# A change to a kernel

A Trainium2 kernel in Tile. Each change is traced through the code before it is run; then its result is given, and at the end why.

## The inputs

From the reference program:

~~~python
D_MODEL = 1024
BATCH = 1
SEQ = 512
DEPTH = 2
A_HEADS = 4
A_HEAD_DIM = 128
D_A = A_HEADS * A_HEAD_DIM
CHUNK = 128
B_GROUPS = 4
D_B = D_MODEL - D_A
B_CONV = 3
D_IN_AB = 2 * D_A + 3 * D_B
D_RNN = D_MODEL
LRU_HEADS = 8
LRU_HEAD_DIM = D_RNN // LRU_HEADS
C_CONV = 4
LRU_C = 8.0
N_GROUPS = 4
EXPERTS_PER_GROUP = 8
N_EXPERTS = N_GROUPS * EXPERTS_PER_GROUP
TOP_K = 2
D_EXPERT = 512
MOE_BLOCK = 128
N_EVEN = (DEPTH + 1) // 2
N_ODD = DEPTH // 2
EPS = 1e-6
kernel_name = "hybrid_gmlp_shortconv_rglru_hmoe"
_drawn_inputs = setup_inputs
def setup_inputs(seed: int = 0) -> dict:
    key = jax.random.key(seed)
    ks = jax.random.split(key, 26)
    def nrm(k, shape, scale):
        return jax.random.normal(k, shape, jnp.float32) * scale
    a8 = jax.random.uniform(ks[17], (N_ODD, D_RNN), jnp.float32, 0.9, 0.999)
    a_base = a8 ** (1.0 / LRU_C)
    c_lambda = jnp.log(a_base) - jnp.log1p(-a_base)
    return {
        "x": nrm(ks[0], (BATCH, SEQ, D_MODEL), 1.0),
        "norm_mix_g": 1.0 + nrm(ks[1], (DEPTH, D_MODEL), 0.05),
        "norm_ffn_g": 1.0 + nrm(ks[2], (DEPTH, D_MODEL), 0.05),
        "norm_final_g": 1.0 + nrm(ks[3], (D_MODEL,), 0.05),
        "ab_w_in": nrm(ks[4], (N_EVEN, D_MODEL, D_IN_AB), D_MODEL ** -0.5),
        "a_ln_g": 1.0 + nrm(ks[5], (N_EVEN, D_A), 0.05),
        "a_ws": nrm(ks[6], (N_EVEN, A_HEADS, CHUNK, CHUNK), CHUNK ** -0.5),
        "a_ws_b": 1.0 + nrm(ks[7], (N_EVEN, A_HEADS, CHUNK), 0.1),
        "b_conv_w": nrm(ks[8], (N_EVEN, B_CONV, D_B), B_CONV ** -0.5),
        "ab_w_out": nrm(ks[9], (N_EVEN, D_A + D_B, D_MODEL), (D_A + D_B) ** -0.5),
        "c_w_in": nrm(ks[10], (N_ODD, D_MODEL, 2 * D_RNN), D_MODEL ** -0.5),
        "c_conv_w": nrm(ks[11], (N_ODD, C_CONV, D_RNN), C_CONV ** -0.5),
        "c_conv_b": nrm(ks[12], (N_ODD, D_RNN), 0.01),
        "c_w_a": nrm(ks[13], (N_ODD, LRU_HEADS, LRU_HEAD_DIM, LRU_HEAD_DIM), LRU_HEAD_DIM ** -0.5),
        "c_b_a": nrm(ks[14], (N_ODD, D_RNN), 0.01),
        "c_w_x": nrm(ks[15], (N_ODD, LRU_HEADS, LRU_HEAD_DIM, LRU_HEAD_DIM), LRU_HEAD_DIM ** -0.5),
        "c_b_x": nrm(ks[16], (N_ODD, D_RNN), 0.01),
        "c_lambda": c_lambda,
        "c_w_out": nrm(ks[18], (N_ODD, D_RNN, D_MODEL), D_RNN ** -0.5),
        "moe_w_rg": nrm(ks[19], (DEPTH, D_MODEL, N_GROUPS), D_MODEL ** -0.5),
        "moe_b_rg": nrm(ks[20], (DEPTH, N_GROUPS), 0.01),
        "moe_w_re": nrm(ks[21], (DEPTH, D_MODEL, N_EXPERTS), D_MODEL ** -0.5),
        "moe_b_re": nrm(ks[22], (DEPTH, N_EXPERTS), 0.01),
        "moe_w_gate": nrm(ks[23], (DEPTH, N_EXPERTS, D_MODEL, D_EXPERT), D_MODEL ** -0.5),
        "moe_w_up": nrm(ks[24], (DEPTH, N_EXPERTS, D_MODEL, D_EXPERT), D_MODEL ** -0.5),
        "moe_w_down": nrm(ks[25], (DEPTH, N_EXPERTS, D_EXPERT, D_MODEL), D_EXPERT ** -0.5),
    }
def setup_inputs(seed=0):
    import zlib
    import numpy as np
    out = dict(_drawn_inputs(seed))
    spreads = {}
    factors = {'c_b_a': 31.624, 'c_b_x': 8.0, 'moe_b_rg': 6.356, 'moe_b_re': 3.293}
    for name, (base, spread) in spreads.items():
        noise = np.random.default_rng([zlib.crc32(name.encode()), seed]).standard_normal(out[name].shape)
        drawn = base * np.exp(spread * noise) if base else spread * noise
        out[name] = __import__('jax').numpy.asarray(drawn.astype(out[name].dtype))
    for name, factor in factors.items():
        out[name] = (out[name] * factor).astype(out[name].dtype)
    return out
~~~

## The kernel

This version passes the check below. Parts that the changes do not touch are left out, as marked.

~~~python
from collections import deque
from contextlib import ExitStack
import concourse.bass as bass
import concourse.tile as tile
from concourse import mybir
from concourse._compat import with_exitstack
F32 = mybir.dt.float32
F32R = mybir.dt.float32r
BF = mybir.dt.bfloat16
I32 = mybir.dt.int32
U32 = mybir.dt.uint32
AF = mybir.ActivationFunctionType
OP = mybir.AluOpType
AX = mybir.AxisListType
ENG = mybir.EngineType
P = 128
T = 512
NT = 4
D = 1024
NJ = 8
NE = 32
CAP = 64
NPAIR = NE // 2
NQ = NPAIR // 2
NOV = 16
NPT = NPAIR + NOV // 2
EPS = 1e-6
RING = 10
AHEAD = 2
FIRST = (0, 4, 1, 5, 2, 3, 6, 7)
WAKE = (18, 7, 9, 5, 3, 16, 4)
BIG = 1.0e6
LOW = -3.0e38
@with_exitstack
def hybrid_trunk(ctx: ExitStack, tc: tile.TileContext, x, norm_mix_g, norm_ffn_g, norm_final_g,
# ... lines 36 to 40 left out
    V, A, G, TE, SY = nc.vector, nc.scalar, nc.gpsimd, nc.tensor, nc.sync
    cons = ctx.enter_context(tc.tile_pool(name="cons", bufs=1))
    ringp = ctx.enter_context(tc.tile_pool(name="ring", bufs=RING))
    big = ctx.enter_context(tc.tile_pool(name="big", bufs=1))
    ps = ctx.enter_context(tc.tile_pool(name="ps", bufs=1, space=bass.MemoryType.PSUM))
    ctx.enter_context(tc.manual_schedule())
    def bank(i, name, shape=(P, 512), dtype=F32):
        return ps.tile(list(shape), dtype, tag=f"b{i}", name=name)
    def f(ap):
        return ap.bitcast(F32)
    stream = []
    def units(kind, u, src, slot="w"):
        n = src.shape[1] * src.shape[2] // 2048
        k = src.shape[1] // n
        for i in range(n):
            stream.append((kind, u, src[:, i * k:(i + 1) * k, :], slot))
    def moe_stream(l):
        slots = ["D1"] + ["w"] * RING + ["Q", "X"] + (["D0", "D1"] + ["w"] * RING) * (NPAIR + 1)
        n = 0
        for i in range(NPAIR):
            parts = [(w, NJ, t) for w in (moe_w_gate, moe_w_up) for t in range(4)]
            if i == 0:
                parts = [parts[k] for k in FIRST]
            for w, k, t in parts + [(moe_w_down, 4, t) for t in range(4)]:
                rows_of_both = w[l, 2 * i:2 * i + 2].rearrange("e (p j) f -> p e j f", j=k)
                stream.append(("moe", i, rows_of_both[:, :, t * k // 4:(t + 1) * k // 4, :], slots[n]))
                n += 1
    Y0 = (4, 5, 6, 7, 0, 1, 2, 3)
    Y1 = tuple(range(NJ))
    def blocks_of(w):
        return w.rearrange("(j p) f -> p j f", p=P)
# ... lines 72 to 78 left out
    for u in (2, 3, 0, 1):
        units("wi1", u, c_w3[:, :, u * 512:(u + 1) * 512])
        if u == 2:
            stream.append(("wax", 0, [w[0].rearrange("h i j -> i h j") for w in (c_w_a, c_w_x)], "C1"))
    for u in range(2):
        units("wo1", u, c_o3[:, :, u * 512:(u + 1) * 512])
    moe_stream(1)
    ring, aside = deque(), deque()
    pos = [0, 0]
    stop_at = [len(stream)]
    free = {"w": RING, "D0": 0, "D1": 1, "Q": 0, "X": 0, "C1": 0}
    def prefetch():
        while pos[0] < stop_at[0] and free[stream[pos[0]][3]]:
            _, _, src, slot = stream[pos[0]]
            pos[0] += 1
            free[slot] -= 1
            pool = ringp if slot == "w" else big
            if isinstance(src, list):
                t = pool.tile([P, len(src), src[0].shape[1], src[0].shape[2]], F32, tag=slot, name="w")
                for i, part in enumerate(src):
                    SY.dma_start(t[:, i], part)
            else:
                t = pool.tile([P, *src.shape[1:]], F32, tag={"X": "C1"}.get(slot, slot), name="w")
                SY.dma_start(t, src)
            if slot == "C1":
                aside.append(t)
            else:
                ring.append((t, slot))
    def take(kind, u):
        while stream[pos[1]][3] == "C1":
            pos[1] += 1
        k, v, _, _ = stream[pos[1]]
        assert (k, v) == (kind, u), (k, v, kind, u)
        pos[1] += 1
        t, slot = ring.popleft()
        used.append(slot)
        return t
    used = deque()
    def done(n=1):
        for _ in range(n):
            free[used.popleft()] += 1
        prefetch()
    bg = deque()
    def later(fn, cost=0.6, must=True):
        bg.append((fn, cost, must))
    def pump(budget):
        while bg and budget > 0:
            fn, cost, _ = bg.popleft()
            fn()
            budget -= cost
    def flush():
        while any(must for _, _, must in bg):
            bg.popleft()[0]()
    def buf(k, shape, name, dtype=F32):
        return big.tile([P, *shape], dtype, tag=f"q{k}", name=name)
    def four(t, name, dtype=F32, tag="Q"):
        four = big.tile([P, 4, t], dtype, tag=tag, name=name)
        return [four[:, k] for k in range(4)]
    def wake(b, n):
        o = bank(b, "wake", (P, P))
        for _ in range(n):
            TE.matmul(o, ident, ident, start=True, stop=True)
    rows0 = big.tile([NJ, P], F32, tag="K", name="rows0")
    SY.dma_start(rows0, norm_mix_g[0].rearrange("(m p) -> m p", p=P))
    xin = [big.tile([P, 2, D], F32, tag=f"C{i}", name="xin") for i in range(2)]
    x_t = x[0].rearrange("(c p) d -> p c d", p=P)
    for c in range(NT):
        SY.dma_start(xin[c // 2][:, c % 2, :], x_t[:, c, :])
    rows = cons.tile([P, P], F32, name="rows")
    V.memset(rows, 0.0)
    vecs = [(0, b_conv_w[0].rearrange("k (m p) -> (k m) p", p=P)),
            (12, a_ln_g[0].rearrange("(m p) -> m p", p=P)),
            (120, a_ws_b[0]),
            (88, norm_mix_g[1].rearrange("(m p) -> m p", p=P)),
            (96, norm_ffn_g.rearrange("l (m p) -> (l m) p", p=P)),
            (16, c_conv_w[0].rearrange("k (m p) -> (k m) p", p=P)),
            (48, c_conv_b[0].rearrange("(m p) -> m p", p=P)),
            (56, c_b_a[0].rearrange("(m p) -> m p", p=P)),
            (64, c_b_x[0].rearrange("(m p) -> m p", p=P)),
            (72, c_lambda[0].rearrange("(m p) -> m p", p=P)),
            (112, norm_final_g.rearrange("(m p) -> m p", p=P))]
    ji = big.tile([P, P], I32, tag="t21", name="ji")
    G.iota(ji, pattern=[[1, P]], base=0, channel_multiplier=-1)
    iota = cons.tile([P, 256], F32, name="iota")
    G.iota(iota, pattern=[[1, 256]], base=0, channel_multiplier=0, allow_small_or_imprecise_dtypes=True)
    pidx = cons.tile([P, NPT], F32, name="pidx")
    G.iota(pidx, pattern=[[P, NPT]], base=0, channel_multiplier=1, allow_small_or_imprecise_dtypes=True)
    prow = cons.tile([P, NPT + 1], F32, name="prow")
    G.iota(prow, pattern=[[P, NPT + 1]], base=0, channel_multiplier=0, allow_small_or_imprecise_dtypes=True)
    ident = cons.tile([P, P], F32, name="ident")
    V.tensor_scalar(ident, ji, 0.0, None, op0=OP.is_equal)
    one = cons.tile([P, 1], F32, name="one")
    V.memset(one, 1.0)
    dummy = cons.tile([P, 1], F32, name="dummy")
    def warm(func):
        A.activation(dummy, one, func)
    warm(AF.Sqrt)
    gcol = cons.tile([P, 2, NJ], F32, name="gcol")
    ws = big.tile([P, NT, P], F32, tag="t20", name="ws")
    wr = cons.tile([P, 2, NJ, 36], F32, name="wr")
    upper = cons.tile([P, P], BF, name="upper")
    ones = cons.tile([P, P], BF, name="ones")
    e64 = cons.tile([P, NE], BF, name="e64")
    lim = cons.tile([P, NE], F32, name="lim")
    rank4 = cons.tile([P, 4], F32, name="rank4")
    cols = cons.tile([P, P], F32, name="cols")
    bw = big.tile([P, NT, P], F32, tag="sm1", name="bw")
    wst = big.tile([P, NT, P], F32, tag="sm2", name="wst")
    lc = cons.tile([P, 2, 8], F32, name="lc")
    half = cons.tile([P, 16], F32, name="half")
    prefetch()
    for r, src in vecs:
        SY.dma_start(rows[r:r + src.shape[0], :], src)
    SY.dma_start(rows[124:126, 0:32], moe_b_re)
    SY.dma_start(rows[124:126, 32:36], moe_b_rg)
    SY.dma_start(ws, a_ws[0].rearrange("h t s -> t h s"))
    for l in range(2):
        SY.dma_start(wr[:, l, :, 0:32], blocks_of(moe_w_re[l]))
        SY.dma_start(wr[:, l, :, 32:36], blocks_of(moe_w_rg[l]))
    SY.dma_start(gcol, norm_ffn_g.rearrange("l (p j) -> p l j", j=NJ))
    def late_constants():
        G.affine_select(ws, ws, pattern=[[0, NT], [-1, P]], compare_op=OP.is_ge, fill=0.0, base=0,
                        channel_multiplier=1)
        V.tensor_scalar(upper, ji, 0.0, None, op0=OP.is_gt)
        V.memset(ones, 1.0)
        V.tensor_scalar(e64, iota[:, 0:NE], float(CAP), ident[:, 0:1], op0=OP.mult, op1=OP.mult)
        V.tensor_scalar(lim, iota[:, 0:NE], float(CAP), float(CAP), op0=OP.mult, op1=OP.add)
        V.tensor_scalar(rank4, iota[:, 0:4], -1.0, 4.0, op0=OP.mult, op1=OP.add)
# ... lines 207 to 222 left out
    def lambda_constants(part):
        if part == 0:
            lam["q"] = big.tile([P, 6, 8], F32, tag="lam", name="q")
        ab, ex, w, w2, acc, lo = (lam["q"][:, k] for k in range(6))
        v = cols[:, 72:80]
        if part == 0:
            V.tensor_scalar(ab, v, -1.0, None, op0=OP.mult)
            V.tensor_tensor(ab, ab, v, op=OP.min)
            A.activation(ex, ab, AF.Exp)
            warm(AF.Silu)
            V.tensor_scalar(half, cols[:, 56:72], 0.5, None, op0=OP.mult)
        elif part == 1:
            V.tensor_scalar(w, ex, 2.0, None, op0=OP.add)
            V.reciprocal(w, w)
# ... lines 237 to 239 left out
            for k in (15, 13, 11):
                V.scalar_tensor_tensor(acc, acc, 1.0 / k, w2, op0=OP.add, op1=OP.mult)
        else:
            for k in (9, 7, 5, 3):
                V.scalar_tensor_tensor(acc, acc, 1.0 / k, w2, op0=OP.add, op1=OP.mult)
            V.scalar_tensor_tensor(acc, acc, 1.0, w, op0=OP.add, op1=OP.mult)
            V.tensor_scalar(lo, v, 0.0, -2.0, op0=OP.min, op1=OP.mult)
            V.scalar_tensor_tensor(lc[:, 0], acc, 4.0, lo, op0=OP.mult, op1=OP.add)
            V.tensor_scalar(lc[:, 1], lc[:, 0], -2.0, None, op0=OP.mult)
    xT = big.tile([P, NJ, T], F32, tag="xres", name="xT")
    def gain_row(r, b0, tag):
        g = big.tile([P, D], F32, tag=tag, name="gain")
        for s in range(2):
            pg = bank(b0 + s, f"pg{s}")
            for i in range(4):
                TE.matmul(pg[:, i * P:(i + 1) * P],
                          ident[:, r + 4 * s + i:r + 4 * s + i + 1].to_broadcast([P, P]), rows,
                          start=True, stop=True)
            A.copy(g[:, s * 512:(s + 1) * 512], pg)
        return g
    def rstd_of(ss, n=NT):
        ms = big.tile([P, 3, n], F32, tag="ms", name="ms", bufs=4)
        V.tensor_scalar(ms[:, 0], ss, 1.0 / D, EPS, op0=OP.mult, op1=OP.add)
        return rsqrt(ms)
    def rsqrt(ms):
        y, t = ms[:, 2], ms[:, 1]
        A.activation(t, ms[:, 0], AF.Sqrt)
        V.reciprocal(y, t)
        V.tensor_tensor(t, y, y, op=OP.mult)
        V.scalar_tensor_tensor(t, t, -0.5, ms[:, 0], op0=OP.mult, op1=OP.mult)
        V.scalar_tensor_tensor(y, t, 1.5, y, op0=OP.add, op1=OP.mult)
        return y
    def square_sums(o, sq, first, last, chunks=range(NT)):
        for c in chunks:
            TE.matmul(o[:, c:c + 1], sq[:, c * P:(c + 1) * P], one, start=first and c == 0,
                      stop=last and c == NT - 1)
    class Normed:
        def __init__(self, rstd, gains, b):
            self.hh = big.tile([P, NJ, T], F32R, tag="A", name="hh")
            self.hl = big.tile([P, NJ, T], F32R, tag="B", name="hl")
            self.gains = gains
            self.row = bank(b, "prow")
            for c in range(NT):
                TE.transpose(self.row[:, c * P:(c + 1) * P], rstd[:, c:c + 1].to_broadcast([P, P]), ident)
            self.h = {}
        def make(self, j):
            if j < NJ:
                h = self.h[j] = buf(j % 2, (T,), "h")
                for o in (h,) if j else (self.hh[:, 0, :], h):
                    V.scalar_tensor_tensor(o, xT[:, j, :], self.gains[:, j:j + 1], self.row, op0=OP.mult, op1=OP.mult)
                if j:
                    A.copy(self.hh[:, j, :], h)
            if j:
                V.tensor_tensor(self.hl[:, j - 1, :], self.h[j - 1], f(self.hh)[:, j - 1, :], op=OP.subtract)
        def begin(self):
            wake(3, WAKE[4])
            self.make(0)
            self.make(1)
            for j in range(2, NJ + 1):
                later(lambda j=j: self.make(j), 2)
    def transposed_input():
        pt = bank(0, "pg0", (P, NJ))
        TE.transpose(pt, rows0, ident[0:NJ, 0:NJ])
        wake(7, WAKE[5])
        gains = cons.tile([P, NJ], F32, name="gains0")
        V.tensor_copy(gains, pt)
        ss = big.tile([P, NT], F32, tag="ss", name="ss")
        for c in range(NT):
            xc = xin[c // 2][:, c % 2, :]
            junk = big.tile([P, D], F32, tag="JK"[c % 2], name="junk")
            A.activation(junk, xc, AF.Square, accum_out=ss[:, c:c + 1])
            if c == NT - 1:
                rstd = rstd_of(ss)
            for s in range(2):
                pt = bank(1 + (2 * c + s) % 4, "pxt", (P, 4, P))
                for i in range(4):
                    TE.transpose(pt[:, i, :], xc[:, (4 * s + i) * P:(4 * s + i + 1) * P], ident)
                (A.copy if c == NT - 1 else V.tensor_copy)(xT[:, 4 * s:4 * s + 4, c * P:(c + 1) * P], pt)
        wake(7, WAKE[6])
        return Normed(rstd, gains, 5)
    par = [0]
    def split(w, lo):
        par[0] += 1
        shape = [P, *w.shape[1:]]
        wh = big.tile(shape, F32R, tag=f"w{par[0] % 2}", name="wh")
        wl = big.tile(shape, F32R, tag=f"w{par[0] % 2 + 2}", name="wl")
        A.copy(wh, w)
        lo.tensor_tensor(wl, w, f(wh), op=OP.subtract)
        return wh, wl
    first = {}
    def ahead(kind, u, lo=V):
        w = take(kind, u)
        first[kind, u] = w, split(w[:, 0, :], lo)
    def unit(kind, u, b0, step, budget=1.9, begin=lambda: None, lo=V, then=lambda: None):
        o = [bank(b0 + m, f"pu{m}") for m in range(4)]
        if (kind, u) not in first:
            ahead(kind, u, lo)
        w, nxt = first.pop((kind, u))
        begin()
        for j in range(NJ):
            wh, wl = nxt
            if j + 1 < NJ:
                if j % 4 == 3:
                    w = take(kind, u)
                nxt = split(w[:, (j + 1) % 4, :], lo)
            else:
                then()
            if j % 4 == 3:
                done()
            step(o, wh, wl, j, j == 0, j == NJ - 1)
            pump(budget)
        flush()
        return o
    def first_out(kind):
        w = take(kind, 0)
        first[kind, 0] = w, split(w[:, :, 0:P], V)
    def columns_of(n, low=1):
        def step(o, wh, wl, j, first, last):
            products = [(wh, n.hh), (wl, n.hh)]
            products.insert(low, (wh, n.hl))
            for i, (a, b) in enumerate(products):
                for m in range(4):
                    TE.matmul(o[m], a[:, m * P:(m + 1) * P], b[:, j, :], start=first and i == 0, stop=last and i == 2)
        return step
    def rows_of(n):
        def step(o, wh, wl, j, first, last):
            for i, (a, b) in enumerate(((n.hh, wh), (n.hl, wh), (n.hh, wl))):
                for c in range(NT):
                    TE.matmul(o[c], a[:, j, c * P:(c + 1) * P], b, start=first and i == 0, stop=last and i == 2)
        return step
    class Y:
        def __init__(self):
            self.parts = {}
        def part(self, tag, n, i):
            if tag not in self.parts:
                self.parts[tag] = big.tile([P, n, T], F32R, tag=tag, name="y")
            return self.parts[tag][:, i, :]
        def hi(self, j):
            return self.part(f"C{j // 4}", 4, j % 4)
        def lo(self, j):
            return self.part("D0", 4, j) if j < 4 else self.part("JK"[j // 2 - 2], 2, j % 2)
        def put(self, j, y, lo=V):
            A.copy(self.hi(j), y)
            lo.tensor_tensor(self.lo(j), y, f(self.hi(j)), op=OP.subtract)
    def mixer0():
        n = transposed_input()
        y = Y()
        step = columns_of(n)
        ahead("wi0", 3, G)
        o = unit("wi0", 3, 0, columns_of(n, 2), 2.0, n.begin, then=lambda: ahead("wi0", 4))
        late_constants()
        gc = [buf(m, (T,), "gc") for m in range(4)]
# ... lines 392 to 396 left out
        later(columns, 0.6)
        later(lambda: warm(AF.Gelu_apprx_tanh), 0.1)
        o = unit("wi0", 4, 4, step, then=lambda: ahead("wi0", 1))
        def conv(m, k):
            if k == 0:
                V.tensor_scalar(gc[m], z[m][:, 0:T], cols[:, m:m + 1], None, op0=OP.mult)
            else:
                V.scalar_tensor_tensor(gc[m], z[m][:, k:k + T], cols[:, 4 * k + m:4 * k + m + 1], gc[m],
                                       op0=OP.mult, op1=OP.add)
        for m in range(4):
            later(lambda m=m, o=o: V.tensor_tensor(z[m][:, 2:], o[m], gc[m], op=OP.mult))
        for m in range(4):
            for k in range(3):
                later(lambda m=m, k=k: conv(m, k))
        o = unit("wi0", 1, 0, rows_of(n), 2.4, then=lambda: ahead("wi0", 2))
        vn = four(T, "vn")
        st = big.tile([P, NT, 6], F32, tag="st", name="st")
        mv = big.tile([P, NT, 2], F32, tag="mv", name="mv")
        ms = big.tile([P, 3, NT], F32, tag="ms0", name="ms")
        def vstat(c, o=o):
            A.activation(vn[c], o[c], AF.Gelu_apprx_tanh)
            V.bn_stats(st[:, c, :], vn[c])
            V.bn_aggr(mv[:, c, :], st[:, c, :])
        def vnorm():
            V.tensor_scalar(ms[:, 0], mv[:, :, 1], 1.0, EPS, op0=OP.mult, op1=OP.add)
            r = rsqrt(ms)
            for c in range(NT):
                V.tensor_scalar(vn[c], vn[c], mv[:, c, 0:1], r[:, c:c + 1], op0=OP.subtract, op1=OP.mult)
            warm(AF.Gelu_apprx_tanh)
        for c in range(NT):
            later(lambda c=c: vstat(c), 0.7)
        later(vnorm, 1.9)
        o = unit("wi0", 2, 4, step, then=lambda: ahead("wi0", 0))
        mixed = []
        mx = {}
        def gate_b(m, o=o):
            V.tensor_tensor(gc[m], o[m], gc[m], op=OP.mult)
        def mix(m):
            mx[m] = bank(4 + m, f"mx{m}")
            for c in range(NT):
                TE.matmul(mx[m][:, c * P:(c + 1) * P], vn[c][:, m * P:(m + 1) * P], wst[:, m, :],
                          start=True, stop=True)
        def bias(m):
            if m == 0:
                mixed.extend(four(T, "mixed"))
            V.scalar_tensor_tensor(mixed[m].rearrange("p (c t) -> p c t", c=NT),
                                   mx[m].rearrange("p (c t) -> p c t", c=NT), cols[:, 12 + m:13 + m],
                                   bw[:, m:m + 1, :].to_broadcast([P, NT, P]), op0=OP.mult, op1=OP.add)
# ... lines 445 to 448 left out
        for m in range(4):
            later(lambda m=m: bias(m))
        for m in range(4):
            later(lambda m=m: y.put(4 + m, gc[m]))
        o = unit("wi0", 0, 0, step, then=lambda: first_out("wo0"))
        def gated(m, o=o):
            if m < 4:
                A.activation(o[m], o[m], AF.Gelu_apprx_tanh)
                V.tensor_tensor(mixed[m], o[m], mixed[m], op=OP.mult)
            if m:
                y.put(m - 1, mixed[m - 1])
        for m in range(5):
            later(lambda m=m: gated(m), 1.2)
        return y
    def mixer1(rstd):
        n = Normed(rstd, cols[:, 88:96], 4)
        y = Y()
        step = columns_of(n)
        tags = ("t20", "t21", "sm1", "sm2")
        wax = []
        def recurrence(h0, o):
            hs = range(h0, h0 + 4)
            if h0:
                d1 = big.tile([P, 4, T], F32, tag="D1", name="xc")
                xc = {h: d1[:, h - h0, :] for h in hs}
            else:
                jk = [big.tile([P, 2, T], F32, tag=t, name="xc") for t in "JK"]
                xc = {h: jk[h // 2][:, h % 2, :] for h in hs}
            tr, ti, tt, ths = {}, {}, {}, []
            def conv(h):
                m = h - h0
                A.activation(xc[h], o[m], AF.Identity, scale=cols[:, 40 + h:41 + h], bias=cols[:, 48 + h:49 + h])
                for k in (2, 1, 0):
                    d = 3 - k
                    V.scalar_tensor_tensor(xc[h][:, d:], o[m][:, :T - d], cols[:, 16 + 8 * k + h:17 + 8 * k + h],
                                           xc[h][:, d:], op0=OP.mult, op1=OP.add)
            def gates(h):
                if not wax:
                    wax.append(aside.popleft())
                for g, th in enumerate((tr, ti)):
                    pg = bank(h0 + (h - h0) // 2 * 2 + g, "pgate")
                    TE.matmul(pg, wax[0][:, g, h, :], xc[h], start=True, stop=True)
                    if (h - h0, g) == (2, 0):
                        ths.extend(four(T, "th"))
                    th[h] = ths[2 * (h - h0) + g - 4] if h - h0 > 1 else buf(2 * (h - h0) + g, (T,), "th")
                    A.activation(th[h], pg, AF.Tanh, scale=0.5, bias=half[:, 8 * g + h:8 * g + h + 1])
            def decay(h):
                tt[h] = big.tile([P, T], F32, tag=tags[h - h0], name="tt")
                A.activation(tt[h], tr[h], AF.Tanh, scale=lc[:, 0, h:h + 1], bias=lc[:, 0, h:h + 1])
                A.activation(tr[h], tr[h], AF.Exp, scale=lc[:, 1, h:h + 1], bias=lc[:, 1, h:h + 1])
                q = tr[h]
                V.tensor_scalar(q, q, 0.5, 0.5, op0=OP.mult, op1=OP.add)
                V.scalar_tensor_tensor(ti[h], ti[h], 1.0, xc[h], op0=OP.add, op1=OP.mult)
                V.scalar_tensor_tensor(xc[h], tt[h], 1.0, q, op0=OP.add, op1=OP.mult)
            def newton(h):
                q = tr[h]
                V.scalar_tensor_tensor(q, xc[h], 2.0, q, op0=OP.subtract, op1=OP.mult)
                V.tensor_tensor(ti[h], ti[h], q, op=OP.mult)
                V.tensor_scalar(q, q, -2.0, -1.0, op0=OP.mult, op1=OP.add)
            def roots():
                for h in hs:
                    A.activation(tt[h], tt[h], AF.Sqrt)
                warm(AF.Gelu_apprx_tanh if h0 else AF.Exp)
            def scan(h):
                V.scalar_tensor_tensor(ti[h], ti[h], -1.0, tt[h], op0=OP.mult, op1=OP.mult)
                V.tensor_tensor_scan(xc[h], tr[h], ti[h], 0.0, op0=OP.mult, op1=OP.add)
            return conv, gates, decay, newton, roots, scan, xc
        def gated(h, o, hs, lo=V):
            if h in hs:
                A.activation(o[h % 4], o[h % 4], AF.Gelu_apprx_tanh)
                V.tensor_tensor(hs[h], o[h % 4], hs[h], op=OP.mult)
            if h - 1 in hs:
                y.put(h - 1, hs[h - 1], lo)
        def queue(*slots):
            for slot in slots:
                for i, t in enumerate(slot):
                    later(lambda t=t: t[0](*t[1:]), 1 if i + 1 == len(slot) else 0)
        o = unit("wi1", 2, 0, columns_of(n, 2), 2.0, n.begin, then=lambda: ahead("wi1", 3, G))
        c, g, d, w, roots, s, hs0 = recurrence(0, o)
        queue([(warm, AF.Exp), (c, 0)], [(c, 1)], [(g, 0), (c, 2)], [(c, 3), (g, 1)], [(d, 0), (w, 0)], [(g, 2), (d, 1), (w, 1)], [(g, 3), (d, 2), (w, 2)], [(d, 3), (w, 3)])
        o = unit("wi1", 3, 4, step, 1, lo=G, then=lambda: ahead("wi1", 0, G))
        roots0, s0 = roots, s
        c, g, d, w, roots, s, hs1 = recurrence(4, o)
        queue([(c, 4)], [(c, 5)], [(c, 6)], [(roots0,),(c, 7), (s0, 0)], [(g, 4), (s0, 1)], [(g, 5), (s0, 2), (s0, 3)], [(g, 6), (d, 4)], [(g, 7), (d, 5)])
        o = unit("wi1", 0, 0, step, 1, lo=G, then=lambda: ahead("wi1", 1, G))
        e = lambda m, lo=V: (gated, m, o, hs0, lo)
        queue([(d, 6)], [(d, 7), (w, 4)], [(roots,), (w, 5)], [e(0,G), (s, 4)], [e(1,G),(w, 6), (s, 5)], [e(2,G),(w, 7), (s, 6)], [e(3,G),(s, 7)], [e(4,G)])
        o = unit("wi1", 1, 4, step, 1, lo=G, then=lambda: first_out("wo1"))
        def freed():
            free["D1"] = 1
            prefetch()
        for m in range(4, 9):
            later(lambda m=m, o=o: gated(m, o, hs1), 1.2)
        later(freed, 0)
        return y
    def project(kind, y, js, b0, moe):
        order = [(0, 0), (1, 0), (0, 1), (1, 1)] + [(m, kh) for m in range(2, NJ) for kh in range(2)]
        ws, o = {}, {}
        def piece(n):
            if n == len(order):
                return None
            m, kh = order[n]
            u = m // 4
            if n == 0:
                w, two = first.pop((kind, 0))
                ws[0] = [w, take(kind, 0)]
                return two
            if u not in ws:
                ws[u] = [take(kind, u) for _ in range(2)]
            w = split(ws[u][kh][:, :, m % 4 * P:(m % 4 + 1) * P], V)
            if (m % 4, kh) == (3, 1):
                done(2)
            return w
        nxt = piece(0)
        for n, (m, kh) in enumerate(order):
            wh, wl = nxt
            nxt = piece(n + 1)
            halves = (slice(0, 256), slice(256, 512)) if moe and m == NJ - 1 else (slice(0, T),)
            for i, h in enumerate(halves):
                if not kh:
                    o[m, i] = bank((b0 + (7 if i else m % 2)) % 8, "po", (P, h.stop - h.start))
                for k, (w, part) in enumerate(((wh, y.hi), (wh, y.lo), (wl, y.hi))):
                    for kk in range(4):
                        TE.matmul(o[m, i], w[:, kk, :], part(js[4 * kh + kk])[:, h], start=kh + k + kk == 0,
                                  stop=(kh, k, kk) == (1, 2, 3))
                if kh:
                    V.tensor_tensor(xT[:, m, h], o[m, i], xT[:, m, h], op=OP.add)
                    if len(halves) > 1 and i == 0:
                        moe.sums()
            if n == 0:
                pump(3.5)
            if n == 1:
                pump(1e9)
                if moe:
                    warm(AF.Sqrt)
                free["Q"] = 1
                prefetch()
            if moe and (m > 1 and not kh or (m, kh) == (1, 1)):
                moe.block(m - 1)
        if moe:
            moe.block(NJ - 1)
    class Moe:
        def __init__(self, l, b0):
            self.l = l
            self.b0 = b0
            s1 = big.tile([P, 512], F32, tag="sm1", name="s1")
            self.s2 = big.tile([P, 512], F32, tag="sm2", name="s2")
            self.rt = [big.tile([P, 512], F32, tag=f"t2{k}", name="rt") for k in range(2)]
# ... lines 597 to 599 left out
            self.eb = big.tile([P, NT, NE], BF, tag="eb", name="eb")
            self.brow = self.sm(36)
            misc = bank(b0 + 2, "misc", (P, 512))
            pb = misc[:, 400:436]
            TE.matmul(pb, ident[:, 124 + l:125 + l].to_broadcast([P, P]), rows[:, 0:36], start=True, stop=True)
            V.tensor_copy(self.brow, pb)
            self.pl = misc[:, 0:144].rearrange("p (c e) -> p c e", c=NT)
            self.ss = misc[:, 144:148]
            self.pr = bank((b0 + 6) % 8, "prank", (P, NT + 1, NE))
            self.sq = None
            self.xh = self.xl = None
            self.st = {}
            self.xt = {}
        def sm(self, *shape):
            n = 1
            for d in shape:
                n *= d
            k = 0 if self.used[0] + n <= 512 else 1
            t = self.rt[k][:, self.used[k]:self.used[k] + n]
            self.used[k] += n
            assert self.used[k] <= 512
            if len(shape) == 1:
                return t
            names = "abcd"[:len(shape)]
            return t.rearrange(f"p ({' '.join(names)}) -> p {' '.join(names)}",
                               **{k: d for k, d in zip(names, shape)})
        def block(self, m):
            sq = buf(m % 2, (T,), "sq")
            for h in (slice(0, 2), slice(2, NT)) if m == NJ - 1 else (slice(0, NT),):
                t = slice(h.start * P, h.stop * P)
                A.activation(sq[:, t], xT[:, m, t], AF.Square)
# ... lines 631 to 635 left out
            if m == 0:
                self.acc = buf(2, (T,), "acc")
                self.sq = sq
                self.xh = big.tile([P, NT, NJ, P], F32R, tag="A", name="xh")
                self.xl = big.tile([P, NT, NJ, P], F32R, tag="B", name="xl")
            elif m < NJ - 1:
                G.tensor_tensor(self.acc, self.sq if m == 1 else self.acc, sq, op=OP.add)
            pt = bank(self.b0 + 3, "ptr")
            for c in range(NT):
                TE.transpose(pt[:, c * P:(c + 1) * P], xT[:, m, c * P:(c + 1) * P], ident)
            def rows_of_block(t):
                return t[:, :, :, 16 * m:16 * m + 16].rearrange("t c j q -> t c q j")
            pt4 = pt.rearrange("t (c q j) -> t c q j", c=NT, j=NJ)
            def parts():
                A.copy(rows_of_block(self.xh), pt4)
                V.tensor_tensor(rows_of_block(self.xl), pt4, rows_of_block(f(self.xh)), op=OP.subtract)
            if m < NJ - 1:
                parts()
            else:
                self.last_parts = parts
        def sums(self):
            square_sums(self.ss, self.acc, False, False)
        def choose(self):
# ... lines 659 to 674 left out
            ix = big.tile([P, NT, 8], U32, tag="ix", name="ix")
# ... lines 676 to 682 left out
            V.tensor_tensor(self.eb, self.e12[:, 0], self.e12[:, 1], op=OP.add)
            wake((self.b0 + 7) % 8, WAKE[0])
            for c in range(NT):
                pr = self.pr[:, c, :]
# ... lines 687 to 703 left out
        def spread(self, q):
            at = self.slot
            if q:
                at = big.tile([P, 2, NT], F32, tag="sq", name="at", bufs=2)
                V.tensor_scalar(at, self.slot, -256.0 * q, None, op0=OP.add)
            self.st[q] = [buf(i, (2, 256), "st", F32R) for i in range(2)]
            tmp = [big.tile([P, 2, 256], F32, tag=f"w{2 + i}", name="tmp") for i in range(2)]
            for c in (2, 3, 0, 1):
                e = G if c > 1 and q == 0 else V
                e.tensor_scalar(tmp[c // 2][:, c % 2], iota[:, 0:256], at[:, 0, c:c + 1], None, op0=OP.is_equal)
                if c < 2:
# ... lines 715 to 719 left out
        def gather(self, q, j, n=256, st=None):
            if j == 0:
                self.xt[q] = big.tile([P, NJ, n], F32, tag=f"C{q % 2}" if q < NQ else "C1", name="xt")
            st = st or (lambda c: self.st[q][c // 2][:, c % 2])
            px = bank((5, 4 if q == 0 else 0)[j % 2] if q < NQ else 5, "px", (P, n))
            for c in range(NT):
                TE.matmul(px, self.xh[:, c, j, :], st(c), start=(c == 0), stop=False)
                TE.matmul(px, self.xl[:, c, j, :], st(c), start=False, stop=(c == NT - 1))
            g = gcol[:, self.l, j:j + 1]
            A.activation(self.xt[q][:, j, :], px, AF.Copy, scale=g)
        def gates(self):
            sm, pr = self.sm, self.pr
            for cc in range(NT):
                TE.matmul(pr[:, NT, :], ones, self.eb[:, cc, :], start=(cc == 0), stop=(cc == NT - 1))
            wake((self.b0 + 7) % 8, WAKE[1])
            cnt, nb, ends, adj, one32 = sm(NE), sm(NE), sm(NE), sm(NE), sm(NE)
            V.tensor_copy(cnt, pr[:, NT, :])
# ... lines 737 to 763 left out
            self.po = big.tile([P, 2 * NT, P], F32, tag="J", name="po")
# ... lines 765 to 767 left out
        def gate_values(self):
# ... lines 769 to 771 left out
            V.tensor_tensor(d21, self.v8[:, :, 1], self.v8[:, :, 0], op=OP.subtract)
            A.activation(ex, ex, AF.Exp)
            A.activation(d21, d21, AF.Exp)
            warm(AF.Silu)
            gsum = sm(NT)
            V.tensor_reduce(gsum, ex, op=OP.add, axis=AX.X)
# ... lines 778 to 786 left out
        def extras(self):
            sm, ends = self.sm, self.ends
            self.obf = big.tile([P, NOV], F32, tag="obf", name="obf")
# ... lines 790 to 800 left out
            self.cnt_i = big.tile([1, 1], I32, tag="cnt_i", name="cnt_i")
            V.tensor_copy(self.cnt_i, nit[0:1, 0:1])
        def by_slot(self):
            pgs = bank(6, "pgs", (P, 2, NPT))
            for i in range(2 * NT):
                TE.matmul(pgs, self.po[:, i], self.gp[:, :, i, :], start=(i == 0), stop=(i == 2 * NT - 1))
            self.gs = big.tile([P, 2, NPT], F32, tag="gs", name="gs")
            V.tensor_copy(self.gs, pgs)
        def slot_rows(self):
            self.sr = big.tile([P, 2, T], F32, tag="K", name="sr")
            for k in range(2):
                pb = bank(6 + k, f"psr{k}")
                for c in range(NT):
                    TE.transpose(pb[:, c * P:(c + 1) * P], self.slots[:, k, c:c + 1].to_broadcast([P, P]), ident)
                A.copy(self.sr[:, k], pb)
        def place(self, col, tag="w0"):
            sp = big.tile([P, T], F32R, tag=tag, name="sp")
            tmp = buf(2, (T,), "tmp")
            V.tensor_scalar(tmp, self.sr[:, 0], col, None, op0=OP.is_equal)
            V.scalar_tensor_tensor(sp, self.sr[:, 1], col, tmp, op0=OP.is_equal, op1=OP.add)
            return sp
        def combine(self, sp, yh, yl, after=None):
            def step(i):
                b = (2, 3, 6, 7)[i % 4]
                pc = bank(b, f"pc{b}")
                if self.l:
                    c, s = divmod(i, 2)
                    d = self.rows[:, c, s * 512:(s + 1) * 512]
                    pairs = [(sp[:, c * P:(c + 1) * P], y[s]) for y in (yh, yl)]
                else:
                    d = xT[:, i, :]
                    pairs = [(y[i // 4][:, i % 4 * P:(i % 4 + 1) * P], sp) for y in (yh, yl)]
                for n, (a, b) in enumerate(pairs):
                    TE.matmul(pc, a, b, start=(n == 0), stop=(n == 1))
                V.tensor_tensor(d, pc, d, op=OP.add)
                if after:
                    after(i, self)
            return [lambda i=i: step(i) for i in range(NJ)]
        def token_rows(self):
            self.rows = big.tile([P, NT, D], F32, tag="xres", name="rows1")
            for c in range(NT):
                G.tensor_tensor(self.rows[:, c, :].rearrange("t (p j) -> t j p", j=NJ), f(self.xh)[:, c],
                                f(self.xl)[:, c], op=OP.add)
        def two(self, o, xt, w, j, first, last, wide):
            for s in range(2):
                TE.matmul(o[64 * s:64 * s + 64, :], xt[:, 64 * s:64 * s + 64], w[s][:, j, wide],
                          start=first, stop=last)
        def experts(self, xt, by, weights, done, between, during=lambda k, j: None, n=2, mixed=False, out="Q"):
            pg, pu = bank(0, "pg"), bank(1, "pu")
            for k, j in [divmod(n * part + i, NJ) for part in (FIRST if mixed else range(2 * NJ // n)) for i in range(n)]:
# ... lines 851 to 856 left out
                if (k, j) == (0, NJ - 1):
                    between(0)
                    sg = big.tile([P, 512], F32, tag="w1", name="sg")
                    A.activation(sg, pg, AF.Silu, scale=by(1))
            hid = big.tile([P, 512], F32, tag="w2", name="hid")
            V.scalar_tensor_tensor(hid, pu, by(1), sg, op0=OP.mult, op1=OP.mult)
# ... lines 863 to 866 left out
            hT = big.tile([P, 4, P], F32, tag="w3", name="hT")
# ... lines 868 to 870 left out
            for k in range(4):
                for s in range(2):
                    if n == 1:
                        w = weights(2, 2 * k + s)
                    elif s == 0:
                        w = weights(2, k)
                    self.two(pd[s], hT[:, k], w, 0, k == 0, k == 3,
                             slice(512 * s, 512 * s + 512) if n > 1 else slice(0, 512))
                done()
            between(3)
            y = four(T, "y", F32R, out)
            yh, yl = y[0:2], y[2:4]
            for s in range(2):
                A.activation(yh[s], pd[s], AF.Copy, scale=by(0))
                V.scalar_tensor_tensor(yl[s], pd[s], by(0), f(yh[s]), op0=OP.mult, op1=OP.subtract)
            return yh, yl
        def blocks(self, after):
            steps = []
            n_over = None
            for p in range(NPAIR):
# ... lines 891 to 894 left out
                rows = [lambda j=j: self.gather(q + 1, j)
                        for j in (range(4 * r, 4 * r + 4) if p > 1 else range(NJ) if p else ())] if q < NQ - 1 else []
                def whole(n):
                    for _ in range(n):
                        if rows:
                            rows.pop(0)()
                        if steps:
                            steps.pop(0)()
                def during(k, j):
                    if (p, k, j) == (0, 1, 3):
                        self.gate_values()
                    if p == 0 and k == 0 and j % 2 == 0:
                        for i in (j, j + 1):
                            self.gather(0, i)
                def between(n):
# ... lines 910 to 917 left out
                    if n == 1:
                        for _ in range(min(2, len(rows))):
                            rows.pop(0)()
                        if steps:
                            steps.pop(0)()
                    if n == 2:
                        while rows or steps:
                            whole(1)
                    if n == 3:
                        sp.append(self.place(pidx[:, p:p + 1], "w0" if p < NPAIR - 1 else "D0"))
                    if p == 0 and n == 1:
                        self.slot_rows()
# ... lines 930 to 933 left out
                def weights(k, part):
                    both = take("moe", p)
                    return [both[:, s] for s in range(2)]
# ... lines 937 to 949 left out
        def overflow(self, n_over):
            slot = big.tile([P, 2, NT], F32, tag="sq", name="slot", bufs=2)
            by = big.tile([P, 2, NOV // 2], F32, tag="go", name="by")
            col = big.tile([P, 1], F32, tag="ocol", name="col")
# ... lines 954 to 956 left out
            nxt = big.tile([P, NOV], F32, tag="nxt", name="nxt")
            eid = big.tile([1, 2], I32, tag="eid", name="eid")
            with tc.For_i(0, n_over, 1):
# ... lines 960 to 964 left out
                for c in range(NT):
                    tmp = big.tile([P, P], F32, tag=f"w{2 + c % 2}", name="tmp")
# ... lines 967 to 971 left out
                def loaded(k, part):
                    src, n = ((moe_w_gate, NJ), (moe_w_up, NJ), (moe_w_down, 4))[k]
                    j, h = (part, 0) if k < 2 else divmod(part, 2)
                    w = []
                    for s in range(2):
                        w.append(big.tile([P, 1, 512], F32, tag=f"sm{s + 1}", name="wo"))
                        e = src[self.l][bass.ds(ids[s], 1)].rearrange("o (p j) f -> p (o j) f", j=n)
                        SY.dma_start(w[s], e[:, j:j + 1, 512 * h:512 * h + 512])
                    return w
# ... lines 981 to 985 left out
                for t, w in ((self.obf, 2), (by[:, 0], 1), (by[:, 1], 1)):
                    n = t.shape[1]
                    V.tensor_copy(nxt[:, 0:n - w], t[:, w:n])
                    V.tensor_copy(t[:, 0:n - w], nxt[:, 0:n - w])
    def moe_after(kind, y, js, l, b0, after, stop_here):
        if stop_here:
            return project(kind, y, js, b0, None)
# ... lines 993 to 1005 left out
    def store():
        o = out[0].rearrange("(c p) d -> p c d", p=P)
        for j in range(NJ):
            pt = bank(j % 8, "pst", (P, NT, P))
            for c in range(NT):
                TE.transpose(pt[:, c, :], xT[:, j, c * P:(c + 1) * P], ident)
            r = buf(j % 4, (NT, P), "r")
            V.tensor_copy(r, pt)
            SY.dma_start(o[:, :, j * P:(j + 1) * P], r)
    class Sums:
        def __init__(self, b):
            self.o = bank(b, "pss", (P, NT))
            self.sq = {}
        def __call__(self, i):
            self.sq[i] = buf(i % 4, (T,), "sq")
            A.activation(self.sq[i], xT[:, i, :], AF.Square)
            for e, a, b in {1: [(G, 1, 0)], 3: [(G, 3, 2), (G, 3, 1)], 7: [(V, 5, 4), (V, 7, 6), (V, 7, 5)]}.get(i, []):
                e.tensor_tensor(self.sq[a], self.sq[a], self.sq[b], op=OP.add)
            if i == 7:
                square_sums(self.o, self.sq[3], True, False)
                wake(1, WAKE[2])
                square_sums(self.o, self.sq[7], False, True)
                wake(1, WAKE[3])
    y = mixer0()
    late = []
    def sums(i, m):
        if not late:
            late.append(Sums(5))
        late[0](i)
# ... lines 1035 to 1043 left out
    def norm_of(k):
        ms = big.tile([P, 3, 1], F32, tag="ms", name="ms", bufs=4)
        x, y, t = ms[:, 0], ms[:, 1], ms[:, 2]
        ss = fin["ss"][:, k]
        def mean():
            V.tensor_tensor(y, ss[:, 0:1], ss[:, 1:2], op=OP.add)
            V.tensor_scalar(x, y, 1.0 / D, EPS, op0=OP.mult, op1=OP.add)
            A.activation(t, x, AF.Sqrt)
        def inverse():
            V.reciprocal(y, t)
            V.tensor_tensor(t, y, y, op=OP.mult)
        def newton():
            V.scalar_tensor_tensor(t, t, -0.5, x, op0=OP.mult, op1=OP.mult)
            V.scalar_tensor_tensor(y, t, 1.5, y, op0=OP.add, op1=OP.mult)
        return [mean, inverse, newton, y]
    def finish(i, m):
        c, s = divmod(i, 2)
        if not fin:
            fin["ss"] = big.tile([P, NT, 2], F32, tag="ss", name="ss")
            fin["r"] = [big.tile([P, D], F32, tag=t, name="r") for t in ("A", "B", "D0", "D1")]
        r = fin["r"]
        def half(k, h):
            return r[k][:, h * 512:h * 512 + 512], m.rows[:, k, h * 512:h * 512 + 512], m.gain[:, h * 512:h * 512 + 512]
# ... lines 1067 to 1072 left out
        step = [(), (), (0, 0), (0, 1), (0, 2), (1, 1), (1, 2), (2, 1)][i]
# ... lines 1074 to 1080 left out
        def scaled(k):
            rstd = fin[k][3]
            a = half(k, 0)[0]
            A.activation(a, a, AF.Copy, scale=rstd)
            a, b, g = half(k, 1)
            V.scalar_tensor_tensor(a, b, rstd, g, op0=OP.mult, op1=OP.mult)
            SY.dma_start(o[:, k, :], r[k])
# ... lines 1088 to 1099 left out
_INS = ['x', 'norm_mix_g', 'norm_ffn_g', 'norm_final_g',
# ... lines 1101 to 1103 left out
_OUTS = [((1, 512, 1024), 'float32')]
def kernel(**inputs):
# ... lines 1106 to 1112 left out
    for name in _INS:
        a = _np.ascontiguousarray(inputs[name])
        arrays[f"in_{name}_dram"] = a
        args.append(nc.dram_tensor(f"in_{name}_dram", a.shape, _mybir.dt.from_np(a.dtype), kind="ExternalInput").ap())
    for i, (shape, dtype) in enumerate(_OUTS):
        dt = _mybir.dt.from_np(_np.dtype(dtype))
        args.append(nc.dram_tensor(f"out_{i}_dram", shape, dt, kind="ExternalOutput").ap())
# ... lines 1120 to 1125 left out
~~~

## The check

Each version is built for the chip and then run in the instruction-level simulator with its race detector on. The run must end, and the outputs must be finite and agree with the reference within bounds. A version can fail by a data race, a semaphore race, a deadlock, NaN or inf, wrong values, a read of memory that it has not written, or a refusal by the build. The simulator fills memory that was never written with NaN and refuses most reads of bytes that still belong to an earlier tile. Tile gives a tile its slot at its first write; tiles of one tag take their slots in the order in which the code first writes them, while other ready work may be reordered; a deadlock over slots is found when the kernel is built. The race detector takes semaphore waits and drains, with what follows from them, as order. Queue order serves between TensorE's matmuls and transposes, except in the row-tile case below; on another engine it does not order a compute instruction's write after an earlier compute instruction's read, whatever the distance. It also counts as data races, when nothing orders them, two engines on one PSUM bank and 32-partition quadrant, reads included; two matmuls from different row tiles of one tiling mode into one bank and quadrant; and two Pool instructions in which different Q7 cores both read or both write the same 16 partitions, the cores being counted from each operand's start partition. A wait on an engine's compute instruction covers its earlier compute instructions. Most reads of SBUF or PSUM bytes last written under another tensor's name are refused, padding included.

## Change 1, to the kernel above

~~~diff
--- before.py
+++ after.py
@@ -169,6 +169,8 @@
     V.tensor_scalar(ident, ji, 0.0, None, op0=OP.is_equal)
     one = cons.tile([P, 1], F32, name="one")
     V.memset(one, 1.0)
+    minus = cons.tile([P, 1], F32, name="minus")
+    V.memset(minus, -1.0)
     dummy = cons.tile([P, 1], F32, name="dummy")
     def warm(func):
         A.activation(dummy, one, func)
@@ -318,32 +320,35 @@
         wake(7, WAKE[6])
         return Normed(rstd, gains, 5)
     par = [0]
-    def split(w, lo):
-        par[0] += 1
-        shape = [P, *w.shape[1:]]
-        wh = big.tile(shape, F32R, tag=f"w{par[0] % 2}", name="wh")
-        wl = big.tile(shape, F32R, tag=f"w{par[0] % 2 + 2}", name="wl")
+    def split(w, lo, into=None):
+        if into:
+            wh, wl = into
+        else:
+            par[0] += 1
+            shape = [P, *w.shape[1:]]
+            wh = big.tile(shape, F32R, tag=f"w{par[0] % 2}", name="wh")
+            wl = big.tile(shape, F32R, tag=f"w{par[0] % 2 + 2}", name="wl")
         A.copy(wh, w)
         lo.tensor_tensor(wl, w, f(wh), op=OP.subtract)
         return wh, wl
-    first = {}
-    def ahead(kind, u, lo=V):
-        w = take(kind, u)
-        first[kind, u] = w, split(w[:, 0, :], lo)
-    def unit(kind, u, b0, step, budget=1.9, begin=lambda: None, lo=V, then=lambda: None):
+    first, halves, rows_ahead = {}, {}, {}
+    def row_of(kind, u, j):
+        if (kind, u, j // 4) not in halves:
+            halves[kind, u, j // 4] = take(kind, u)
+        return halves[kind, u, j // 4][:, j % 4, :]
+    def ahead(kind, u, lo=V, j=0, into=None):
+        rows_ahead[kind, u, j] = split(row_of(kind, u, j), lo, into)
+    def unit(kind, u, b0, step, budget=1.9, begin=lambda: None, lo=lambda j: V, then=lambda: None):
         o = [bank(b0 + m, f"pu{m}") for m in range(4)]
-        if (kind, u) not in first:
-            ahead(kind, u, lo)
-        w, nxt = first.pop((kind, u))
+        if (kind, u, 0) not in rows_ahead:
+            ahead(kind, u, lo(0))
         begin()
         for j in range(NJ):
-            wh, wl = nxt
-            if j + 1 < NJ:
-                if j % 4 == 3:
-                    w = take(kind, u)
-                nxt = split(w[:, (j + 1) % 4, :], lo)
-            else:
+            wh, wl = rows_ahead.pop((kind, u, j))
+            if j + 1 == NJ:
                 then()
+            elif (kind, u, j + 1) not in rows_ahead:
+                ahead(kind, u, lo(j + 1), j + 1)
             if j % 4 == 3:
                 done()
             step(o, wh, wl, j, j == 0, j == NJ - 1)
@@ -504,7 +509,7 @@
                 q = tr[h]
                 V.scalar_tensor_tensor(q, xc[h], 2.0, q, op0=OP.subtract, op1=OP.mult)
                 V.tensor_tensor(ti[h], ti[h], q, op=OP.mult)
-                V.tensor_scalar(q, q, -2.0, -1.0, op0=OP.mult, op1=OP.add)
+                A.activation(q, q, AF.Identity, scale=-2.0, bias=minus)
             def roots():
                 for h in hs:
                     A.activation(tt[h], tt[h], AF.Sqrt)
@@ -523,17 +528,41 @@
             for slot in slots:
                 for i, t in enumerate(slot):
                     later(lambda t=t: t[0](*t[1:]), 1 if i + 1 == len(slot) else 0)
-        o = unit("wi1", 2, 0, columns_of(n, 2), 2.0, n.begin, then=lambda: ahead("wi1", 3, G))
+        def begin():
+            warm(AF.Exp)
+            n.begin()
+        def shelf():
+            hi, lo = (big.tile([P, 4, T], F32R, tag=t, name="ahead") for t in ("C0", "D0"))
+            return [(hi[:, k], lo[:, k]) for k in range(4)]
+        shelves = {}
+        def put_ahead(u, j, lo=V):
+            if j == 0:
+                shelves[u] = shelf()
+            ahead("wi1", u, lo, j, shelves[u][j])
+        def while_idle():
+            both = big.tile([P, 4, T], F32R, tag="D1", name="ahead")
+            ahead("wi1", 3)
+            for j in (1, 2):
+                ahead("wi1", 3, V, j, (both[:, j - 1], both[:, j + 1]))
+            row_of("wi1", 3, 4)
+            put_ahead(0, 0)
+            put_ahead(0, 1)
+        o = unit("wi1", 2, 0, columns_of(n, 2), 2.0, begin, then=while_idle)
         c, g, d, w, roots, s, hs0 = recurrence(0, o)
-        queue([(warm, AF.Exp), (c, 0)], [(c, 1)], [(g, 0), (c, 2)], [(c, 3), (g, 1)], [(d, 0), (w, 0)], [(g, 2), (d, 1), (w, 1)], [(g, 3), (d, 2), (w, 2)], [(d, 3), (w, 3)])
-        o = unit("wi1", 3, 4, step, 1, lo=G, then=lambda: ahead("wi1", 0, G))
+        p = put_ahead
+        queue([(c, 0), (p, 0, 2, G)], [(c, 1), (p, 0, 3, G)], [(g, 0), (c, 2)], [(c, 3), (g, 1)], [(d, 0), (w, 0)],
+              [(g, 2), (d, 1), (w, 1)], [(g, 3), (d, 2), (w, 2)], [(d, 3), (w, 3)])
+        o = unit("wi1", 3, 4, step, 1, lo=lambda j: G if j in (3, 4) else V)
         roots0, s0 = roots, s
         c, g, d, w, roots, s, hs1 = recurrence(4, o)
-        queue([(c, 4)], [(c, 5)], [(c, 6)], [(roots0,),(c, 7), (s0, 0)], [(g, 4), (s0, 1)], [(g, 5), (s0, 2), (s0, 3)], [(g, 6), (d, 4)], [(g, 7), (d, 5)])
-        o = unit("wi1", 0, 0, step, 1, lo=G, then=lambda: ahead("wi1", 1, G))
-        e = lambda m, lo=V: (gated, m, o, hs0, lo)
-        queue([(d, 6)], [(d, 7), (w, 4)], [(roots,), (w, 5)], [e(0,G), (s, 4)], [e(1,G),(w, 6), (s, 5)], [e(2,G),(w, 7), (s, 6)], [e(3,G),(s, 7)], [e(4,G)])
-        o = unit("wi1", 1, 4, step, 1, lo=G, then=lambda: first_out("wo1"))
+        queue([(roots0,), (c, 4)], [(s0, 0), (c, 5)], [(s0, 1), (c, 6)], [(g, 4), (s0, 2), (c, 7)],
+              [(g, 5), (s0, 3), (p, 1, 0)], [(g, 6), (d, 4), (p, 1, 1)], [(g, 7), (d, 5), (p, 1, 2)],
+              [(w, 4), (d, 6), (p, 1, 3)])
+        o = unit("wi1", 0, 0, step, 1, lo=lambda j: G if j == 4 else V)
+        e = lambda m: (gated, m, o, hs0)
+        queue([(d, 7), (w, 5)], [(roots,), (w, 6)], [(w, 7), (s, 4)], [e(0), (s, 5)], [e(1), (s, 6)], [e(2), (s, 7)],
+              [e(3)], [e(4)])
+        o = unit("wi1", 1, 4, step, 1, then=lambda: first_out("wo1"))
         def freed():
             free["D1"] = 1
             prefetch()
~~~

### Trace

**Step 1. Hunks in order.**
- H1: new `minus` [P,1] F32 in `cons`, memset to -1.0 on VectorE.
- H2: `split` gains `into`; `first` is joined by `halves` and `rows_ahead`; `row_of`, `ahead` and `unit` now key rows by (kind, u, j); `lo` becomes a function of j. Touches ring tag `w`, tags `w0`..`w3` and the `used` queue.
- H3: the last line of `newton` moves to ScalarE, with `bias=minus`.
- H4: `mixer1` gets shelves in `C0` and `D0`, `both` in `D1`, `while_idle`, moved `warm(AF.Exp)`, and new queue orders over banks 0-7 and tags `q0`-`q3`, `Q`, `t20`, `t21`, `sm1`, `sm2`.

**Step 2. `minus` and ScalarE's line.** Is the operand legal and written? `V.memset(minus, -1.0)` stands beside `one`'s memset, before any use, under that name. The Trainium skill's ScalarE page gives `func(scale*in+bias)` with a [128,1] pointer bias. The old form was q·(-2)-1; doubling is exact, so the fused form rounds once to the same value. Before it, VectorE reads q in `ti*q`; Tile supplies the cross-engine wait. `scan` reads `tr[h]` afterwards on VectorE, again a tracked dependency. Growth is one tiny constant; the total cannot be formed.

**Step 3. `take`/`done` by hand.** Stream: 2c0, 2c1, wax, 3c0, 3c1, 0c0, 0c1, 1c0, 1c1, then four wo1 chunks.
- Unit 2, j=3: `ahead(...,4)` takes 2c1, and `done` pops 2c0, whose rows 0-3 are all split.
- j=7: `then` runs `while_idle`, taking 3c0, then 3c1 by `row_of("wi1", 3, 4)`, then 0c0. `used` is [2c1,3c0,3c1,0c0]; `done` pops 2c1, fully read.
- Unit 3: j=2 splits row 3, j=3 splits row 4 from the held 3c1; `done` pops 3c0, whose rows 0-3 have been read. j=7 pops 3c1 after row 7 was split at j=6.
- Unit 0: j=3 takes 0c1, pops 0c0 (rows 2,3 were split in unit 3). The pump after j=4 takes 1c0, after 0c1, so the assertion order holds. j=7 pops 0c1.
- Unit 1: j=3 takes 1c1, pops 1c0 (row 3 split by the last pump of unit 0). `then` takes wo1; `done` pops 1c1.

Every popped chunk has all its readers already in the code, so a prefetch never waits for a later reader. Is 0c0 in the ring at `while_idle`? Ten slots serve `w`, and once wax is issued nothing of another slot kind stands before it. Where `C1` is freed is left out, but the old code also needed wax issued before 3c0 at this same point.

**Step 4. Tags `w0`-`w3`.** Row 7 of unit 2 has one parity; `ahead("wi1", 3)` takes the other, last used by row 6, whose matmuls are already issued. Rows 1 and 2 go to `both` without moving `par`. At j=2, row 3 takes the parity opposite to row 0's. In units 0 and 1, row 4 follows the previous unit's row 7 or row 4..7 chain with finished readers. No tile waits on a reader coming after it.

**Step 5. `both` in `D1`.** Indices: j=1 gives planes 0 and 2, j=2 gives 1 and 3, all distinct. Could stream prefetch take `D1` meanwhile? After 12 `w` chunks the next entry is moe's `D1`; the twelfth is issued at unit 2's last `done`, already before the old `d1` was written in unit 0. A free count there would have put that weight tile before `d1` in the old code too, held until the MoE, with `xc` stuck behind it. So the count is 0 until `freed`, or the stream is stopped. `d1` (`xc` of 4..7) is first written by conv(4) in unit 0's first pump, after steps 1 and 2 of unit 3 read `both`.

**Step 6. Shelves in `C0` and `D0`.** Shelf 0 is first written in `while_idle`; earlier holders (gather's `xt`, the last `sp`) belong to the MoE before `mixer1`. Shelf 0's readers are steps 0-3 of unit 0. Shelf 1 opens with (p,1,0): which trip? Each slot costs 1 and `pump(1)` runs one slot, so list item 4 runs after step j=4. Steps 0-3 are issued. Shelf 1's readers are steps 0-3 of unit 1. `y.hi(0)` in `C0` and `y.lo(0)` in `D0` are first written by `e(1)`, item 4 of unit 1's queue, after step 4. One trip earlier would have put Y's write in front of a shelf reader; this order does not. Moe's `D0` entry lies behind `D1` in the stream and so cannot intrude.

**Step 7. Are rows ready when popped?** Unit 0 pops row 2 at j=2 and row 3 at j=3; both were made by unit 3's items 0 and 1. Unit 1's rows 0-3 come from items 4-7 of unit 0, and `flush` empties the rest. No KeyError.

**Step 8. Recurrence order.** Group 0: `roots0` comes after all d and w of unit 3. Scans 0-3 run in items 1-4.
- g4 (item 3) reuses `q0,q1`, last read by s0,0 in item 1. g5 (item 4) reuses `q2,q3`, read by s0,1 in item 2. g6 (item 5) takes `Q`, last read by s0,3 in item 4.
- d4 (item 5) reuses `t20` after s0,0; d5, d6, d7 likewise.
- Banks: g4 and g5 write 4,5 after conv 4 and 5; g6, g7 write 6,7 after conv 6 and 7 (items 2, 3).

Group 1: d7 in item 0, `roots` in item 1, w4..w7 by item 2, s4..s7 in items 2-5; every scan follows its own newton and roots. `newton` does not touch `tt`, so w6 and w7 after `roots` are harmless. `e` binds unit 0's `o`, since the queue is built before `o` is reassigned.

**Step 9. Units' banks.** Unit 0 writes banks 0-3 after gates 0-3 finished in unit 3; unit 1 writes 4-7 after g7 (item 6 of unit 0). Unit 3 writes bank 4 after every `make` read `prow`, flushed in unit 2. Tile guards each by bank.

**Step 10. Tables and types.** `warm(AF.Exp)` moved ahead is a performance matter; the build places the loads. Shelf slices are F32R, written by a copy and a subtract and read as 2-D [P,512], as `step` slices them. GpSimd touches only SBUF in `p(0,2,G)` and the `lo` lambdas. `project`'s local `halves` only shadows the new dictionary, and `first_out` still writes `first`. All printed `unit` calls pass a function or the default for `lo`; lines inside `mixer0` are left out.

**Step 11. Weighing.** No fault was found. The riskiest new access is the write of shelf 1 and then Y into `C0`/`D0`; it closes by the item positions (p,1,0) and `e(1)`, both after step j=4 of their units. Residual doubt lies in the unseen frees of `C1` and `D1` and in exact space. The forecast is a pass.

Verdict before the run: it passes the check (chance of passing: 88 in 100).

### Result

The version passed the check. It also gave the right result on a Trainium2 chip.

## Why change 1 passed

A near version deadlocked:

~~~text
DeadlockException: Deadlock detected!
Tile w_5764 (needed by I-5765, InstDMACopy from kernel.py::102) is waiting for a slot of tag 'D1' of pool 'big' (bufs=1); all of that tag's slots are held by xc_5311.
Tile th_5399 (needed by I-5400, InstActivation from kernel.py::499) is waiting for a slot of tag 'q0' of pool 'big' (bufs=1); all of that tag's slots are held by th_5168.
Tile pgate_5425 (needed by I-5426, InstMatmult from kernel.py::495) is waiting for a slot of tag 'b4' of pool 'ps' (bufs=1); all of that tag's slots are held by pgate_5397.
If the tiles on a line above must be live at the same time, raise bufs= for their tag or give some of them another tag.
[cut]
~~~

From that version to this one:

~~~diff
--- before.py
+++ after.py
@@ -532,22 +532,35 @@
             warm(AF.Exp)
             n.begin()
-        def rows_of_3():
+        def shelf():
             hi, lo = (big.tile([P, 4, T], F32R, tag=t, name="ahead") for t in ("C0", "D0"))
+            return [(hi[:, k], lo[:, k]) for k in range(4)]
+        shelves = {}
+        def put_ahead(u, j, lo=V):
+            if j == 0:
+                shelves[u] = shelf()
+            ahead("wi1", u, lo, j, shelves[u][j])
+        def while_idle():
             both = big.tile([P, 4, T], F32R, tag="D1", name="ahead")
-            for j in range(6):
-                ahead("wi1", 3, V, j, (hi[:, j], lo[:, j]) if j < 4 else (both[:, j - 4], both[:, j - 2]))
-        o = unit("wi1", 2, 0, columns_of(n, 2), 2.0, begin, then=rows_of_3)
+            ahead("wi1", 3)
+            for j in (1, 2):
+                ahead("wi1", 3, V, j, (both[:, j - 1], both[:, j + 1]))
+            row_of("wi1", 3, 4)
+            put_ahead(0, 0)
+            put_ahead(0, 1)
+        o = unit("wi1", 2, 0, columns_of(n, 2), 2.0, begin, then=while_idle)
         c, g, d, w, roots, s, hs0 = recurrence(0, o)
-        queue([(c, 0)], [(c, 1)], [(g, 0), (c, 2)], [(c, 3), (g, 1)], [(d, 0), (w, 0)], [(g, 2), (d, 1), (w, 1)],
-              [(g, 3), (d, 2), (w, 2)], [(d, 3), (w, 3)])
-        o = unit("wi1", 3, 4, step, 1, then=lambda: ahead("wi1", 0))
+        p = put_ahead
+        queue([(c, 0), (p, 0, 2, G)], [(c, 1), (p, 0, 3, G)], [(g, 0), (c, 2)], [(c, 3), (g, 1)], [(d, 0), (w, 0)],
+              [(g, 2), (d, 1), (w, 1)], [(g, 3), (d, 2), (w, 2)], [(d, 3), (w, 3)])
+        o = unit("wi1", 3, 4, step, 1, lo=lambda j: G if j in (3, 4) else V)
         roots0, s0 = roots, s
         c, g, d, w, roots, s, hs1 = recurrence(4, o)
-        queue([(c, 4)], [(c, 5), (roots0,)], [(c, 6)], [(g, 4), (c, 7)], [(g, 5), (s0, 0), (s0, 1)],
-              [(g, 6), (s0, 2), (d, 4)], [(g, 7), (s0, 3), (d, 5)], [(w, 4), (d, 6)])
-        o = unit("wi1", 0, 0, step, 1, lo=lambda j: G if j < 5 else V, then=lambda: ahead("wi1", 1))
+        queue([(roots0,), (c, 4)], [(s0, 0), (c, 5)], [(s0, 1), (c, 6)], [(g, 4), (s0, 2), (c, 7)],
+              [(g, 5), (s0, 3), (p, 1, 0)], [(g, 6), (d, 4), (p, 1, 1)], [(g, 7), (d, 5), (p, 1, 2)],
+              [(w, 4), (d, 6), (p, 1, 3)])
+        o = unit("wi1", 0, 0, step, 1, lo=lambda j: G if j == 4 else V)
         e = lambda m: (gated, m, o, hs0)
-        queue([(d, 7), (w, 5)], [(roots,), (w, 6)], [(w, 7), e(0)], [e(1), (s, 4)], [e(2), (s, 5)], [e(3), (s, 6)],
-              [e(4), (s, 7)])
+        queue([(d, 7), (w, 5)], [(roots,), (w, 6)], [(w, 7), (s, 4)], [e(0), (s, 5)], [e(1), (s, 6)], [e(2), (s, 7)],
+              [e(3)], [e(4)])
         o = unit("wi1", 1, 4, step, 1, then=lambda: first_out("wo1"))
         def freed():
~~~

The place most likely to break is slot reuse between the two recurrences. `gates(4)` and `gates(5)` write `buf(2 * (h - h0) + g, ...)`, tags `q0`,`q1` and `q2`,`q3`, still held by the `th` tiles of heads 0 and 1 until `scan` reads `tr[h], ti[h]`.

The passing queue puts `(s0, 0)` in item 1 and `(s0, 1)` in item 2, before `(g, 4)` in item 3 and `(g, 5)` in item 4. `(s0, 2)` and `(s0, 3)` likewise precede `(g, 6)`, which takes `Q`.

The near version had `[(g, 4), (c, 7)], [(g, 5), (s0, 0), (s0, 1)]`. Its message says th_5399 waits for `q0`, held by th_5168: head 4's `tr` against head 0's, since only the first head of each recurrence puts a `th` in `q0`, and the old tile's last reader comes later under `tc.manual_schedule()`. The `b4` line likely follows: `gates(5)` reuses bank 4, held by pgate_5397 until the stuck I-5400 has read it. The `D1` line is likely a consequence too: xc_5311 cannot be released while its later readers are stuck.

The rule follows from the message, with the stated slot rule: with bufs=1, a tile's first write must come after the old holder's last access in the written order where that access depends on work held up behind the write. The deadlock left no program for a chip.

The trace in hindsight. The forecast was right. Step 8 decided it: it placed `s0,0` and `s0,1` before g4 and g5, and `s0,3` before g6, the order the near version broke. Step 11 ranked the `C0`/`D0` shelves as riskier; no run shown tests that.

Step 6 is false in "One trip earlier would have put Y's write in front of a shelf reader". `pump` follows `step`, so item 3 runs after step j=3, the last shelf reader; the write must move two trips earlier, to item 2, to precede it (not run).

Steps 3 and 5 rested partly on left-out frees of `C1` and `D1`; the passing result settles that they cause no deadlock here, and that space suffices.

To carry over. When a manually scheduled queue interleaves two phases that share bufs=1 tags, list for each tag the old tile's last reader and the new tile's first writer by queue item, and check that the reader comes first.
